# A change to a kernel

A Trainium2 kernel in Tile for eight cores. Each change is traced through the code before it is run; then its result is given, and at the end why.

## The inputs

From the reference program:

~~~python
D_MODEL = 1024
BATCH = 1
SEQ = 4096
DEPTH = 1
DEC_BATCH = 1
DEC_SEQ = 2048
PAST_LEN = 128
HEAD_DIM = 64
ATTN_HEADS = 8
ATTN_KV_HEADS = 2
ATTN_GROUP = ATTN_HEADS // ATTN_KV_HEADS
ATTN_WIDTH = ATTN_HEADS * HEAD_DIM
ATTN_KV_WIDTH = ATTN_KV_HEADS * HEAD_DIM
WINDOW = 128
BLOCK = 128
REL_BUCKETS = 32
REL_MAX_DIST = 128
DN_HEADS = 4
DN_KEY_DIM = 64
DN_VAL_DIM = 64
DN_QK_WIDTH = DN_HEADS * DN_KEY_DIM
DN_WIDTH = DN_HEADS * DN_VAL_DIM
DN_CONV = 5
DN_CONV_DIM = 2 * DN_QK_WIDTH + DN_WIDTH
DN_CHUNK = 64
MEM_TOKENS = 256
MEM_HEADS = 4
MEM_WIDTH = MEM_HEADS * HEAD_DIM
MIX_WIDTH = ATTN_WIDTH + DN_WIDTH + MEM_WIDTH
IN_SPLITS = (ATTN_WIDTH, ATTN_KV_WIDTH, ATTN_KV_WIDTH, ATTN_WIDTH,
             DN_QK_WIDTH, DN_QK_WIDTH, DN_WIDTH, DN_WIDTH, 2 * DN_HEADS, 2 * DN_HEADS,
             MEM_WIDTH, MEM_WIDTH)
IN_WIDTH = 2 * ATTN_WIDTH + 2 * ATTN_KV_WIDTH + 2 * DN_QK_WIDTH + 2 * DN_WIDTH + 4 * DN_HEADS + 2 * MEM_WIDTH
LN_EPS = 1e-5
~~~

The reference program's inputs, by name, type and shape, before any split over the cores:

~~~text
x_prompt: bfloat16 [1, 4096, 1024]
x_sample: bfloat16 [1, 2048, 1024]
mem_prompt: bfloat16 [1, 256, 1024]
mem_sample: bfloat16 [1, 256, 1024]
ln_in_g: bfloat16 [1024]
ln_in_b: bfloat16 [1024]
rel_bias: bfloat16 [32, 8]
w_in: bfloat16 [1, 1024, 2832]
attn_sink: bfloat16 [1, 8]
dn_conv: bfloat16 [1, 5, 768]
dn_A_log: bfloat16 [1, 2, 4]
dn_dt_bias: bfloat16 [1, 2, 4]
dn_norm_g: bfloat16 [1, 64]
w_mem_kv: bfloat16 [1, 1024, 512]
w_out: bfloat16 [1, 1024, 1024]
ln_g: bfloat16 [1, 1024]
ln_b: bfloat16 [1, 1024]
~~~

## The kernel

This version passes the check below. Parts that the changes do not touch are left out, as marked.

~~~python
from contextlib import ExitStack
import ml_dtypes
import numpy as np
import concourse.bass as bass
from concourse import mybir
from concourse.libnrt import PhysicalAddress, logical_to_physical_core_id
from concourse.kernels.custom_comms.operand import get_peer_info
from concourse.kernels.custom_comms.mesh import tile_mesh_allgather_device
BF = mybir.dt.bfloat16
F32 = mybir.dt.float32
ALU = mybir.AluOpType
ACTF = mybir.ActivationFunctionType
AX = mybir.AxisListType
GROUPS = [list(range(8))]
ALPHA = 2.0 ** 0.25
NEG = 29952.0
NT = 6
SEQ_TILES = ((0, 1, 2, 3), (4, 5))
def input_shard_spec():
    ax = ("core_a", "core_b", "hbm")
    return {
        "mem_prompt": (None, ax, None),
        "mem_sample": (None, ax, None),
    }
def _bucket(rel):
    n = abs(rel)
    if n < 8:
        b = n
    else:
        b = 8 + sum(n >= t for t in (12, 16, 23, 32, 46, 64, 91))
    return b + (16 if rel > 0 else 0)
class _Consts:
    def __init__(self):
        self.parts, self.at, self.n = [], {}, 0
    def add(self, name, a):
        a = np.asarray(a, np.float32)
        full = np.zeros((128, a.shape[1]), np.float32)
        full[: a.shape[0]] = a
        self.at[name] = (self.n, a.shape[1])
        self.parts.append(full)
        self.n += a.shape[1]
    def array(self):
        return np.concatenate(self.parts, 1).astype(ml_dtypes.bfloat16)
def _make_consts():
# ... lines 45 to 61 left out
        same = (a // (2 * s)) == (b // (2 * s))
# ... lines 63 to 65 left out
    c.add("eye16", np.tile(np.eye(16).reshape(1, 256), (128, 1)))
# ... lines 67 to 79 left out
    return c
def kernel(tc, ins, outs, dbg=None):
    nc = tc.nc
    es = ExitStack()
    with es:
        _body(nc, tc, ins, outs, es, dbg)
def _address(logical, arm):
    return PhysicalAddress.from_phys(logical_to_physical_core_id(logical, arm.node_id_4), node_id=arm.node_id_4)
def _merge(*gens):
    live = [[g, 0, n] for g, n in gens]
    while live:
        e = min(live, key=lambda e: e[1] / e[2])
        try:
            next(e[0])
            e[1] += 1
        except StopIteration:
            live.remove(e)
def _body(nc, tc, ins, outs, es, dbg):
    pid = nc.partition_id()
    V, A, G, T = nc.vector, nc.scalar, nc.gpsimd, nc.tensor
    def bc(ap, axis, n):
        u = ap.unsqueeze(axis)
        shape = list(u.shape)
        shape[axis] = n
        return u.broadcast_to(shape)
    def dump(name, ap):
        if dbg is not None:
            dbg(nc, name, ap)
    C = _make_consts()
# ... lines 109 to 118 left out
    per = es.enter_context(tc.sbuf_pool(name="per", bufs=1, side="left"))
    psa = es.enter_context(tc.psum_pool(name="psa", bufs=4))
    psb = es.enter_context(tc.psum_pool(name="psb", bufs=4))
    def ps(dt=F32, pool=psa):
        return pool.tile([128, 512 if dt == F32 else 1024], dt, name="ps", tag="ps")
    def pd(dt=F32):
        return ps(dt, psb)
    turn = [0]
    def evac(out, in_, scale=None, pat="AV"):
        turn[0] += 1
        if pat[turn[0] % len(pat)] == "V":
            if scale is None:
                V.tensor_copy(out, in_)
            else:
                V.tensor_scalar(out, in_, scale, None, ALU.mult)
        else:
            A.activation(out, in_, ACTF.Copy, scale=1.0 if scale is None else scale)
    nearly = C.at["onehot"][0]
    cst = per.tile([128, nearly], BF, name="cst")
    def K(name):
        o, n = C.at[name]
        if o >= nearly:
            return cst_early[:, o - nearly:o - nearly + n]
        return cst[:, o:o + n]
    ident = K("ident")
    nid = C.at["ones"][0]
    nc.sync.dma_start(out=cst[:, 0:nid], in_=consts_d[:, 0:nid])
    xT = per.tile([128, 8, 840], BF, name="xT")
    gb = per.tile([128, 2, 8], F32, name="gb")
    gb16 = per.tile([128, 2, 8], BF, name="gb16")
    tab = per.tile([128, 12], F32, name="tab")
    mhalf = per.tile([128, 64], F32, name="mhalf")
    V.memset(mhalf[:], -0.5)
    one = per.tile([128, 1], F32, name="one")
    V.memset(one[:], 1.0)
    pay = [per.tile([128, 2, 4, 64], BF, name=f"pay{i}") for i in range(2)]
    SI = per.tile([128, 8, 2, 64], BF, name="SI")
    oT = [per.tile([128, 2, 4, 128], BF, name=f"oT{t}") for t in range(NT)]
    ng = per.tile([128, 64], BF, name="ng")
    zs = [per.tile([128, 1024], BF, name=f"zs{t}") for t in range(NT)]
    mids = ExitStack()
    mid = mids.enter_context(tc.sbuf_pool(name="mid", bufs=1, side="left"))
    kE = (mid.tile([128, 2, 768], BF, name="kEp"), mid.tile([128, 2, 512], BF, name="kEs"))
    vE = (mid.tile([128, 6, 128], BF, name="vEp"), mid.tile([128, 4, 128], BF, name="vEs"))
    qT = mid.tile([128, 4, 768], BF, name="qT")
    mqT = mid.tile([128, 2, 768], BF, name="mqT")
    qkv = [mid.tile([128, 768], BF, name=f"qkv{t}") for t in range(NT)]
    kTm = [mid.tile([128, 2, 2, 256], BF, name=f"kTm{s}") for s in range(2)]
    vm = [mid.tile([128, 2, 2, 128], BF, name=f"vm{s}") for s in range(2)]
    for t in (*kE, *kTm):
        V.memset(t[:], 0.0)
    sk16 = mid.tile([128, 8], BF, name="sk16")
    sk = mid.tile([128, 2, 8], F32, name="sk")
    bias = mid.tile([128, 8, 384], BF, name="bias")
    edge = mid.tile([128, 2, 128], BF, name="edge")
    N48 = [128, NT, 8]
    def t48(name):
        return mid.tile(N48, F32, name=name)
    be = t48("be")
    g16 = mid.tile(N48, BF, name="g16")
    ce = mid.tile([128, 3, NT, 8], F32, name="ce")
    nb, nbg = t48("nb"), t48("nbg")
    gtp = mid.tile([128, NT, 2, 2], F32, name="gtp")
    def pow_mhalf(pool, dst, src, mul, eps, n, rows=128):
        tmp = pool.tile([128, n], F32, name="powt", tag="powt")
        G.tensor_scalar(tmp[0:rows], src, mul, eps, ALU.mult, ALU.add)
        G.tensor_tensor(dst, tmp[0:rows], mhalf[0:rows, 0:n], ALU.pow)
# ... lines 186 to 191 left out
    def wload(name, lo, hi, pool, eng):
        wk[name] = pool.tile([128, 8, hi - lo], BF, name="w_" + name)
        eng.dma_start(out=wk[name][:], in_=w2[:, :, lo:hi])
    def xload(t):
        x = xin.tile([128, 1024], BF, name="x", tag="x", bufs=7)
# ... lines 197 to 214 left out
    wm = proj.tile([128, 8, 512], BF, name="w_mem")
# ... lines 216 to 219 left out
    cst_early = proj.tile([128, C.n - nearly], BF, name="cst_early")
    nc.sync.dma_start(out=cst_early[:], in_=consts_d[:, nearly:])
    cw16 = proj.tile([128, 5, 6], BF, name="cw16")
    cw = proj.tile([128, 5, 6], F32, name="cw")
# ... lines 224 to 226 left out
    dtA16 = proj.tile([128, 2, 8], BF, name="dtA16")
# ... lines 228 to 231 left out
    rb = proj.tile([33, 8], BF, name="rb")
# ... lines 233 to 239 left out
    ya, mn, ab, ex, lg, bb = (proj.tile(N48, F32, name=n) for n in ("ya", "mn", "ab", "ex", "lg", "bb"))
    eA = proj.tile([128, 8], F32, name="eA")
    yab = proj.tile([128, NT, 16], F32, name="yab")
    dtA = proj.tile([128, 2, 8], F32, name="dtA")
    def norm(t, x):
        n = 128 if t < 6 else 72
        st = xin.tile([128, 2, 6], F32, name="st", tag="st")
        for h in range(2):
            V.bn_stats(st[0:n, h, :], x[0:n, h * 512:(h + 1) * 512])
        mv = xin.tile([128, 2], F32, name="mv", tag="mv")
        V.bn_aggr(mv[0:n], st[0:n])
        rs = xin.tile([128, 1], F32, name="rs", tag="rs")
        pow_mhalf(xin, rs[0:n], mv[0:n, 1:2], 1.0, 1e-5, 1, n)
        V.tensor_scalar(x[0:n], x[0:n], mv[0:n, 0:1], rs[0:n], ALU.subtract, ALU.mult)
        xs.append(x)
    def to_xT(tiles, base):
        for k in range(8):
            p = pd(BF) if k % 2 else ps(BF)
            w = 0
            for t in tiles:
                n = 128 if t < 6 else 72
                T.transpose(p[:, w:w + n], xs[t][0:n, k * 128:(k + 1) * 128], ident[0:n, 0:n])
                w += n
            if k % 2 == 0:
                V.tensor_scalar(xT[:, k, base:base + w], p[:, 0:w], gb[:, 0, k:k + 1], gb[:, 1, k:k + 1], ALU.mult, ALU.add)
            else:
                A.activation(xT[:, k, base:base + w], p[:, 0:w], ACTF.Identity, bias=gb[:, 1, k:k + 1], scale=gb[:, 0, k:k + 1])
# ... lines 267 to 272 left out
    RG = ((0, 512), (512, 256))
    def cproj(lhs, lo, n):
        p = ps()
        for k in range(8):
            T.matmul(p[:, 0:n], lhsT=lhs(k), rhs=xT[:, k, lo:lo + n], start=(k == 0), stop=(k == 7))
        return p
    mine = proj.tile([128, 1280], BF, name="mine")
    def kproj(g):
        lo, n = RG[g]
        p = cproj(lambda k: wk["kv"][:, k, 0:128], lo, n)
        for kv in range(2):
            h = slice(64 * kv, 64 * kv + 64)
            evac(kE[g][h, kv, 128:128 + n], p[h, 0:n])
        evac(mine[:, g * 256:g * 256 + 128], p[:, 0:128])
        evac(mine[:, g * 256 + 128:g * 256 + 256], p[:, n - 128:n])
    def vproj(t):
        p = ps()
        for k in range(8):
            T.matmul(p[:, 0:128], lhsT=xT[:, k, t * 128:(t + 1) * 128], rhs=wk["kv"][:, k, 128:256], start=(k == 0), stop=(k == 7))
        g, b = (0, t) if t < 4 else (1, t - 4)
        evac(vE[g][:, b + 1, :], p[:, 0:128])
        if b == 0:
            evac(mine[:, 512 + g * 256:512 + g * 256 + 128], p[:, 0:128])
        if t in (3, 5):
            evac(mine[:, 512 + g * 256 + 128:512 + g * 256 + 256], p[:, 0:128])
    hT = (proj.tile([128, 6, 516], BF, name="hTp"), proj.tile([128, 6, 260], BF, name="hTs"))
    def dproj(g):
        lo, n = RG[g]
        for j in range(6):
            p = cproj(lambda k: wk["dn"][:, k, j * 128:(j + 1) * 128], lo, n)
            evac(hT[g][:, j, 2:2 + n], p[:, 0:n])
# ... lines 304 to 308 left out
    diag = proj.tile([128, 6, 5, 128], BF, name="diag")
# ... lines 310 to 320 left out
    every = proj.tile([128, 8, 1280], BF, name="every")
# ... lines 322 to 325 left out
    for g, n in ((0, 512), (1, 256)):
# ... lines 327 to 332 left out
        for hp in range(2):
# ... lines 334 to 338 left out
            vmt[g, hp] = tmp = xin.tile([128, 256], BF, name="vmt", tag="vmt")
# ... lines 340 to 346 left out
        for side, at in ((0, 0), (1, n + 2)):
# ... lines 348 to 374 left out
    vb8 = proj.tile([8, 512], BF, name="vb8")
    V.tensor_copy(vb8[:], p[0:8, :])
    vd = nc.dram_tensor("bias_v", [8, 512], BF)
# ... lines 378 to 396 left out
    pv = p[:, 0:144].rearrange("p (a t d h) -> p a t d h", a=3, t=NT, d=2)
# ... lines 398 to 405 left out
    for par in range(2):
# ... lines 407 to 413 left out
        for hp in range(2):
# ... lines 415 to 421 left out
    dn = ds.enter_context(tc.sbuf_pool(name="dn", bufs=1, side="left"))
    drs = ExitStack()
    dr = drs.enter_context(tc.sbuf_pool(name="dr", bufs=2, side="left"))
    wqp = wB.tile([128, 8, 512], BF, name="w_qp")
    for k in range(8):
        G.tensor_copy(wqp[:, k, :].rearrange("p (t g e) -> p g t e", g=2, t=4), wk["q"][:, k, :].rearrange("p (g t e) -> p g t e", g=2, t=4))
    def rest_proj():
# ... lines 429 to 435 left out
        for g, (lo, n) in enumerate(RG):
            for tt in range(4):
                p = cproj(lambda k: wqp[:, k, tt * 128:(tt + 1) * 128], lo, n)
                evac(qT[:, tt, lo:lo + n], p[:, 0:n], scale=-0.125, pat="A")
                yield
            for j in range(2):
                p = cproj(lambda k: wk["mq"][:, k, j * 128:(j + 1) * 128], lo, n)
                evac(mqT[:, j, lo:lo + n], p[:, 0:n], scale=0.125, pat="A")
                yield
    def six(shape, name):
        four = [dn.tile(shape, BF, name=f"{name}{t}") for t in range(4)]
        return four + four[2:4]
    R = six([128, 2, 4, 128], "R")
    QKD = six([128, 2, 4, 128], "QKD")
    KG = six([128, 8, 128], "KG")
    kd = six([128, 2, 256], "kd")
    vb = [qkv[t][:, 0:512].rearrange("p (d c) -> p d c", d=2) for t in range(NT)]
    kTz = [dn.tile([128, 4, 128], BF, name=f"kTz{i}") for i in range(2)]
    for i in range(2):
        G.memset(kTz[i][:], 0.0)
    KRs = {}
    def b4(ap):
        return bc(ap, 1, 4)
    def prep(t):
        sq = dr.tile([128, 512], BF, name="sq", tag="sq", bufs=1)
        V.tensor_tensor(sq[:], qkv[t][:, 0:512], qkv[t][:, 0:512], ALU.mult)
        ss = dr.tile([128, 8], F32, name="ss", tag="ss")
        V.tensor_reduce(ss[:], sq[:].rearrange("p (h e) -> p h e", h=8), AX.X, ALU.add)
        rn = dr.tile([128, 8], F32, name="rn", tag="rn")
        pow_mhalf(dr, rn[:], ss[:], 1.0, 1e-6, 8)
        V.tensor_scalar(rn[:, 0:4], rn[:, 0:4], 0.125, None, ALU.mult)
        qk = dr.tile([128, 512], BF, name="qk", tag="qk")
        V.tensor_tensor(qk[:].rearrange("p (h e) -> p h e", h=8), qkv[t][:, 0:512].rearrange("p (h e) -> p h e", h=8), bc(rn[:], 2, 64), ALU.mult)
        kk = bc(qk[:, 256:512].rearrange("p (h e) -> p h e", h=4), 1, 2)
        qq = bc(qk[:, 0:256].rearrange("p (h e) -> p h e", h=4), 1, 2)
        vv = bc(qkv[t][:, 512:768].rearrange("p (h e) -> p h e", h=4), 1, 2)
        def scaled(dst, src_, co, eng=G):
            eng.tensor_tensor(dst.rearrange("p d (h e) -> p d h e", h=4), src_, bc(co.rearrange("p (d h) -> p d h", d=2), 3, 64), ALU.mult)
        kb = dr.tile([128, 2, 256], BF, name="kb", tag="kb")
        kbg = dr.tile([128, 2, 256], BF, name="kbg", tag="kbg", bufs=1)
        qg = dr.tile([128, 2, 256], BF, name="qg", tag="qg")
        scaled(kb[:], kk, nb[:, t])
        scaled(kbg[:], kk, nbg[:, t])
        scaled(qg[:], qq, ce[:, 0, t])
        scaled(kd[t][:], kk, ce[:, 1, t], V)
        scaled(vb[t], vv, be[:, t], V)
        yield
        KR = dr.tile([128, 2, 3, 128], BF, name="KR", tag="KR")
        p = pd(BF)
        i = 0
        for hp in range(2):
            hs = slice(hp * 128, hp * 128 + 128)
            for s_ in (kb[:, 0, hs], kb[:, 1, hs], qk[:, hs]):
                T.transpose(p[:, i * 128:(i + 1) * 128], s_, ident)
                i += 1
        for hp in range(2):
            T.transpose(p[:, i * 128:(i + 1) * 128], qk[:, 256 + hp * 128:256 + hp * 128 + 128], ident)
            i += 1
        evac(KR[:].rearrange("p a b c -> p (a b c)"), p[:, 0:768])
        kz = kTz[t % 2]
        for par in range(2):
            h = slice(64 * par, 64 * par + 64)
            evac(kz[h].rearrange("p (hp par) c -> p hp par c", par=2)[:, :, par, :], p[h, 768:1024].rearrange("p (hp c) -> p hp c", hp=2))
        p = pd(BF)
        i = 0
        for srcs in (kbg, qg):
            for d in range(2):
                for hp in range(2):
                    T.transpose(p[:, i * 128:(i + 1) * 128], srcs[:, d, hp * 128:hp * 128 + 128], ident)
                    i += 1
        evac(KG[t][:].rearrange("p a c -> p (a c)"), p[:, 0:1024])
        yield
        D = dr.tile([128, 4, 2, 128], BF, name="D", tag="D")
        for d, (inc, strict, neg) in enumerate((("le", "gt", "negf"), ("ge", "lt", "negb"))):
            rhsG = dr.tile([128, 4, 128], BF, name="rhsG", tag="rhsG")
            G.tensor_tensor(rhsG[:], b4(K(inc)), bc(g16[:, t, d * 4:d * 4 + 4], 2, 128), ALU.mult)
            p = pd()
            T.matmul(p[:], lhsT=K(strict), rhs=rhsG[:], start=True, stop=False)
            T.matmul(p[:], lhsT=ident, rhs=b4(K(neg)), start=False, stop=True)
            A.activation(D[:, :, d, :], p[:].rearrange("p (h c) -> p h c", h=4), ACTF.Exp)
        KRs[t] = (KR, D, kz)
        yield
    def prep_all(ts):
        for t in ts:
            yield from prep(t)
    _merge((rest_proj(), 30), (prep_all((4, 5)), 6))
    pb.close()
    wop = es.enter_context(tc.sbuf_pool(name="wop", bufs=1, side="right"))
    wo = wop.tile([128, 8, 1024], BF, name="wo")
    nc.sync.dma_start(out=wo[:], in_=ins["w_out"][0].rearrange("(k p) c -> p k c", p=128))
    dr2 = ds.enter_context(tc.sbuf_pool(name="dr2", bufs=2, side="right"))
    nz = [nc.dram_tensor(f"nz{i}", [8, 129, 128], BF) for i in range(12)]
    for z in nz:
        nc.sync.dma_start(out=z[:, :, :].rearrange("m r c -> (m r) c"), in_=zero_d[:, :])
    ed = [nc.dram_tensor(f"ed{t}", [8, 129, 128], BF) for t in range(NT)]
    def diag_ap(h):
        return bass.AP(h[:, :, :].tensor, 0, [[16 * 128 + 16, 64], [128, 16], [1, 16]])
    def full_ap(h):
        return h[:, 0:128, :].rearrange("m r c -> r m c")
    hand = {}
    def wave1(ts):
        for t in ts:
            if t not in KRs:
                yield from prep(t)
        E, Mf = {}, {}
        blk = dr2.tile([128, 16, 16], BF, name="blk", tag="blk")
        for i, t in enumerate(ts):
            KR, D, kz = KRs[t]
            E[t] = dr2.tile([128, 8, 128], BF, name="E", tag="E", bufs=4)
            Mf[t] = dr2.tile([128, 4, 128], BF, name="Mf", tag="Mf", bufs=4)
            for h in range(4):
                p = pd()
                T.matmul(p[:, 0:384], lhsT=kz[:, h, :], rhs=KR[:, h // 2].rearrange("p a c -> p (a c)"), start=True, stop=True)
                V.tensor_tensor(Mf[t][:, h, :], p[:, 0:128], D[:, h, 0, :], ALU.mult)
                V.tensor_tensor(E[t][:, 4 + h, :], p[:, 128:256], D[:, h, 1, :], ALU.mult)
                V.tensor_tensor(QKD[t][:, :, h, :], bc(p[:, 256:384], 1, 2), D[:, h], ALU.mult)
                yield
            p = pd(BF)
            for h in range(4):
                T.transpose(p[:, h * 128:(h + 1) * 128], Mf[t][:, h, :], ident)
            evac(E[t][:, 0:4, :].rearrange("p h c -> p (h c)"), p[:, 0:512], pat="A")
            nc.sync.dma_start(out=full_ap(ed[t]), in_=E[t][:])
            nc.sync.dma_start(out=blk[64 * i:64 * i + 64], in_=diag_ap(ed[t]))
            yield
        Wb = dr2.tile([128, 16, 16], F32, name="Wb", tag="Wb", bufs=1)
        V.tensor_copy(Wb[:].rearrange("p a b -> p (a b)"), K("eye16"))
        for r in range(1, 16):
            prod = dr2.tile([128, 16, 16], F32, name="prod", tag="prod", bufs=1)
            V.tensor_tensor(prod[:, 0:r, 0:r], bc(blk[:, r, 0:r], 1, r), Wb[:, 0:r, 0:r].rearrange("p l c -> p c l"), ALU.mult)
            V.tensor_reduce(Wb[:, r, 0:r], prod[:, 0:r, 0:r], AX.X, ALU.add)
            if r % 4 == 3:
                yield
        w1 = dr2.tile([128, 16, 16], BF, name="w1", tag="w1", bufs=1)
        w2_ = dr2.tile([128, 16, 16], BF, name="w2_", tag="w2_", bufs=1)
        V.tensor_copy(w1[:], Wb[:])
        V.tensor_copy(w2_[:], Wb[:].rearrange("p a b -> p b a"))
        WA, WB = {}, {}
        for i, t in enumerate(ts):
            h = slice(64 * i, 64 * i + 64)
            nc.sync.dma_start(out=diag_ap(nz[2 * t]), in_=w1[h])
            nc.sync.dma_start(out=diag_ap(nz[2 * t + 1]), in_=w2_[h])
            WA[t] = dr2.tile([128, 8, 128], BF, name="WA", tag="WA", bufs=2)
            WB[t] = dr2.tile([128, 8, 128], BF, name="WB", tag="WB", bufs=2)
            nc.sync.dma_start(out=WA[t][:], in_=full_ap(nz[2 * t]))
            nc.sync.dma_start(out=WB[t][:], in_=full_ap(nz[2 * t + 1]))
        yield
        hand[ts] = E, Mf, WA, WB
    def wave2(ts):
        E, Mf, WA, WB = hand[ts]
        cur = {}
        for t in ts:
            cur[t, 0] = (WB[t][:, 0:4], WA[t][:, 0:4], Mf[t][:])
            cur[t, 1] = (WA[t][:, 4:8], WB[t][:, 4:8], E[t][:, 4:8])
        for s in range(4, 7):
            zt = {}
            for t in ts:
                for d, lev in enumerate(("lev_f", "lev_b")):
                    mask = K(lev).rearrange("p (s c) -> p s c", s=3)[:, s - 4]
                    Rc, Qc, M = cur[t, d]
                    Mm = dr2.tile([128, 4, 128], BF, name="Mm", tag="Mm", bufs=4)
                    G.tensor_tensor(Mm[:], M, b4(mask), ALU.mult)
                    p = pd()
                    for h in range(4):
                        T.matmul(p[:, h * 128:(h + 1) * 128], lhsT=Mm[:, h, :], rhs=Qc[:, h, :], start=True, stop=True)
                    zt[t, d] = dr2.tile([128, 4, 128], BF, name="Zt", tag="Zt", bufs=4)
                    V.tensor_tensor(zt[t, d][:], p[:].rearrange("p (h c) -> p h c", h=4), b4(ident), ALU.add)
                    yield
            for t in ts:
                for d in range(2):
                    Rc, Qc, M = cur[t, d]
                    Zt = zt[t, d]
                    p = pd()
                    for h in range(4):
                        T.matmul(p[:, h * 128:(h + 1) * 128], lhsT=Zt[:, h, :], rhs=Rc[:, h, :], start=True, stop=True)
                    if s < 6:
                        p2 = pd()
                        for h in range(4):
                            T.matmul(p2[:, h * 128:(h + 1) * 128], lhsT=Rc[:, h, :], rhs=Zt[:, h, :], start=True, stop=True)
                        evac(Rc.rearrange("p h c -> p (h c)"), p[:], pat="A")
                        evac(Qc.rearrange("p h c -> p (h c)"), p2[:], pat="AAAV")
                    else:
                        evac(R[t][:, d].rearrange("p h c -> p (h c)"), p[:], pat="AAV")
                    yield
    states = {}
    for sq_ in range(2):
        for d in range(2):
            pair = [dn.tile([128, 2, 256], BF, name=f"S{sq_}{d}{i}") for i in range(2)]
            for x in pair:
                V.tensor_copy(x[:], bc(K("state0"), 1, 2))
            states[sq_, d] = pair
    def scan_step(sq_, d, step):
        tl = SEQ_TILES[sq_]
        t = tl[step] if d == 0 else tl[-1 - step]
        So, Sn = states[sq_, d][step % 2], states[sq_, d][1 - step % 2]
        p = pd()
        for hp in range(2):
            T.matmul(p[:, hp * 256 + 64:hp * 256 + 192], lhsT=ident, rhs=vb[t][:, d, hp * 128:hp * 128 + 128], start=True, stop=False, skip_group_check=True)
            T.matmul(p[:, hp * 256:hp * 256 + 256], lhsT=KG[t][:, d * 2 + hp, :], rhs=So[:, hp, :], start=False, stop=True, skip_group_check=True)
        Y = dr2.tile([128, 4, 128], BF, name="Y", tag="Y")
        evac(Y[:].rearrange("p h c -> p (h c)"), p[:], pat="AAV")
        yield
        p = pd()
        for h in range(4):
            T.matmul(p[:, h * 128:(h + 1) * 128], lhsT=R[t][:, d, h, :], rhs=Y[:, h, :], start=True, stop=True)
        vn = dr2.tile([128, 4, 128], BF, name="vn", tag="vn")
        evac(vn[:].rearrange("p h c -> p (h c)"), p[:], pat="AAV")
        yield
        p = pd()
        for hp in range(2):
            T.matmul(p[:, hp * 256:hp * 256 + 256], lhsT=kd[t][:, d, hp * 128:hp * 128 + 128], rhs=vn[:, hp * 2:hp * 2 + 2, :], start=True, stop=True)
        for hp in range(2):
            for par in range(2):
                h = slice(64 * par, 64 * par + 64)
                V.scalar_tensor_tensor(Sn[h, hp, par * 128:par * 128 + 128], So[h, hp, par * 128:par * 128 + 128], gtp[h, t, d, hp:hp + 1],
                                       p[h, hp * 256 + par * 128:hp * 256 + par * 128 + 128], ALU.mult, ALU.add)
        p = pd()
        for h in range(4):
            hp, par = h // 2, h % 2
            T.matmul(p[:, h * 128:(h + 1) * 128], lhsT=So[:, hp, par * 128:par * 128 + 128], rhs=KG[t][:, 4 + d * 2 + hp, :], start=True, stop=False)
            T.matmul(p[:, h * 128:(h + 1) * 128], lhsT=vn[:, h, :], rhs=QKD[t][:, d, h, :], start=False, stop=True)
        evac(oT[t][:, d].rearrange("p h c -> p (h c)"), p[:], pat="AAV")
        yield
    def final_state(sq_):
        for d in range(2):
            Sf = states[sq_, d][len(SEQ_TILES[sq_]) % 2]
            p = pd(BF)
            for hp in range(2):
                for par in range(2):
                    i = hp * 2 + par
                    T.transpose(p[:, i * 128:(i + 1) * 128], Sf[:, hp, par * 128:par * 128 + 128], ident)
            m0 = d * 2
            pv = p[:, 0:512].rearrange("p (hp c) -> p hp c", hp=2)
            to = pay[sq_]
            V.tensor_copy(to[0:64, 0, m0:m0 + 2, :], pv[0:64, :, 0:64])
            V.tensor_copy(to[64:128, 0, m0:m0 + 2, :], pv[64:128, :, 192:256])
            V.tensor_copy(to[0:64, 1, m0:m0 + 2, :], Sf[0:64, :, 64:128])
            V.tensor_copy(to[64:128, 1, m0:m0 + 2, :], Sf[64:128, :, 128:192])
        yield
    def lockstep(*gens):
        gens = list(gens)
        while gens:
            for g in list(gens):
                try:
                    next(g)
                except StopIteration:
                    gens.remove(g)
                yield
    def chain_of(*gens):
        for g in gens:
            yield from g
    def exchange(sq_, pool):
        ev = pool.tile([128, 8, 2, 4, 64], BF, name="ev")
        ATz = pool.tile([128, 8, 4, 128], BF, name="ATz")
        Sin = pool.tile([128, 8, 4, 64], BF, name="Sin")
        V.memset(ATz[:], 0.0)
        V.memset(Sin[:, 0], 0.0)
        tile_mesh_allgather_device(tc, ev[:].rearrange("p r a m e -> p r (a m e)"), pay[sq_][:].rearrange("p a m e -> p (a m e)"),
                                   "R P F -> S P R F", replica_groups=GROUPS)
        return ev, ATz, Sin
    def prefix(sq_, ev, ATz, Sin):
        for par in range(2):
            h = slice(64 * par, 64 * par + 64)
            V.tensor_copy(ATz[h, :, :, par * 64:par * 64 + 64], ev[h, :, 0, :, :])
        V.tensor_copy(SI[:, sq_ * 4:sq_ * 4 + 4].rearrange("p m a e -> p m (a e)"), bc(K("si"), 1, 4))
        yield
        for s in range(7):
            for d in range(2):
                r = s if d == 0 else 7 - s
                p = pd()
                for hp in range(2):
                    m = d * 2 + hp
                    T.matmul(p[:, hp * 64:hp * 64 + 64], lhsT=ident, rhs=ev[:, r, 1, m, :], start=True, stop=False)
                    T.matmul(p[:, hp * 64:hp * 64 + 64], lhsT=ATz[:, r, m, :], rhs=Sin[:, s, m, :], start=False, stop=True)
                evac(Sin[:, s + 1, d * 2:d * 2 + 2].rearrange("p m e -> p (m e)"), p[:, 0:128], pat="VA"[d])
            yield
        for d in range(2):
            idx = pid if d == 0 else 7 - pid
            for par in range(2):
                h = slice(64 * par, 64 * par + 64)
                m = sq_ * 4 + d * 2
                V.tensor_copy(SI[h, m:m + 2, par, :], Sin[h, bass.ds(idx, 1), d * 2:d * 2 + 2, :].squeeze(1))
        yield
    def fin1(t, fin):
        g = 0 if t < 4 else 1
        po = psb.tile([128, 512], F32, name="po", tag="ps")
        for h in range(4):
            for d in range(2):
                T.matmul(po[:, h * 64:h * 64 + 64], lhsT=oT[t][:, d, h, :], rhs=SI[:, g * 4 + d * 2 + h // 2, h % 2, :], start=(d == 0), stop=(d == 1))
        sq = fin.tile([128, 256], F32, name="sqo", tag="sqo")
        A.activation(sq[:], po[:, 0:256], ACTF.Square)
        ss = fin.tile([128, 4], F32, name="sso", tag="sso")
        V.tensor_reduce(ss[:], sq[:].rearrange("p (h e) -> p h e", h=4), AX.X, ALU.add)
        rn = fin.tile([128, 4], F32, name="rno", tag="rno")
        pow_mhalf(fin, rn[:], ss[:], 1.0 / 64, 1e-6, 4)
        z = zs[t][:, 512:768]
        z3 = z.rearrange("p (h e) -> p h e", h=4)
        V.tensor_tensor(z3, z3, bc(ng[:], 1, 4), ALU.mult)
        V.tensor_tensor(z3, z3, bc(rn[:], 2, 64), ALU.mult)
        V.tensor_tensor(z, po[:, 0:256], z, ALU.mult)
    st8 = {}
    def fin2(t, fin, bank):
        tok = slice(t * 128, t * 128 + 128)
        p = pd(BF)
        for k in range(2):
            T.transpose(p[:, k * 128:(k + 1) * 128], zs[t][:, 512 + k * 128:640 + k * 128], ident)
        mT = fin.tile([128, 2, 128], BF, name="mT2", tag="mT2")
        A.activation(mT[:].rearrange("p k c -> p (k c)"), p[:, 0:256], ACTF.Copy, scale=1.0 / ALPHA)
        y = [bank(), bank()]
        for n in range(2):
            T.matmul(y[n][:], lhsT=ident, rhs=xT[:, n * 4:n * 4 + 4, tok], start=True, stop=False)
            for k in range(2):
                T.matmul(y[n][:], lhsT=mT[:, k, :], rhs=wo[:, 4 + k, n * 512:(n + 1) * 512], start=False, stop=(k == 1))
        st8[t] = y
    def fin3(t, fin, lng):
        y = st8[t]
        st = fin.tile([128, 2, 6], F32, name="st2", tag="st2")
        for n in range(2):
            V.bn_stats(st[:, n, :], y[n][:])
        mv = fin.tile([128, 2], F32, name="mv2", tag="mv2")
        V.bn_aggr(mv[:], st[:])
        rs = fin.tile([128, 1], F32, name="rs2", tag="rs2")
        pow_mhalf(fin, rs[:], mv[:, 1:2], 1.0, 1e-5 / ALPHA ** 2, 1)
        nmr = fin.tile([128, 1], F32, name="nmr", tag="nmr")
        V.scalar_tensor_tensor(nmr[:], mv[:, 0:1], -1.0, rs[:], ALU.mult, ALU.mult)
        yo = zs[t][:]
        for n in range(2):
            A.activation(yo[:, n * 512:(n + 1) * 512], y[n][:], ACTF.Identity, bias=nmr[:], scale=rs[:])
        V.tensor_tensor(yo, yo, lng[:, 0, :], ALU.mult)
        V.tensor_tensor(yo, yo, lng[:, 1, :], ALU.add)
    def gains(pool):
        lng = pool.tile([128, 2, 1024], BF, name="lng", bufs=1)
        nc.sync.dma_start(out=lng[:, 0, :], in_=ins["ln_g"][0].partition_broadcast(128))
        nc.sync.dma_start(out=lng[:, 1, :], in_=ins["ln_b"][0].partition_broadcast(128))
        return lng
    early = ExitStack()
    def sample_end():
        drs.close()
        with tc.sbuf_pool(name="xs", bufs=1, side="left") as pool:
            got = exchange(1, pool)
            for _ in range(6):
                yield
            yield from prefix(1, *got)
        fe = early.enter_context(tc.sbuf_pool(name="fe", bufs=2, side="left"))
        lng = gains(fe)
        for t in (4, 5):
            while t not in attended:
                yield
            fin1(t, fe)
            yield
            fin2(t, fe, pd)
            fin3(t, fe, lng)
            yield
    attended = set()
    def dn_all():
        yield from wave1((4, 5))
        yield from lockstep(wave2((4, 5)), wave1((0, 1)))
        yield from lockstep(wave2((0, 1)),
                            chain_of(lockstep(chain_of(scan_step(1, 0, 0), scan_step(1, 0, 1)),
                                              chain_of(scan_step(1, 1, 0), scan_step(1, 1, 1))),
                                     final_state(1), wave1((2, 3))))
        yield from lockstep(chain_of(wave2((2, 3)),
                                     lockstep(chain_of(*(scan_step(0, 1, i) for i in range(4))),
                                              chain_of(scan_step(0, 0, 2), scan_step(0, 0, 3))),
                                     final_state(0)),
                            chain_of(scan_step(0, 0, 0), scan_step(0, 0, 1)),
                            sample_end())
    def attend(t):
        g, b = (0, t) if t < 4 else (1, t - 4)
        nblk = 4 if g == 0 else 2
        tok = slice(t * 128, t * 128 + 128)
        nm = atp.tile([128, 12], F32, name="nm", tag="nm")
        rsum = atp.tile([128, 12], F32, name="rsum", tag="rsum")
        prs, pTs, pos = {}, {}, {}
        def scores(i):
            p = ps()
            if i < 8:
                kv, tt = i // 4, i % 4
                if b == 0:
                    T.matmul(p[:, 0:128], lhsT=K("ones"), rhs=edge[:, 0, :], start=True, stop=False, skip_group_check=True)
                elif b == nblk - 1:
                    T.matmul(p[:, 256:384], lhsT=K("ones"), rhs=edge[:, 1, :], start=True, stop=False, skip_group_check=True)
                T.matmul(p[:, 0:384], lhsT=qT[:, tt, tok], rhs=kE[g][:, kv, b * 128:b * 128 + 384], start=b not in (0, nblk - 1), stop=True, skip_group_check=True)
                sneg = atp.tile([128, 384], F32, name="sneg", tag="sneg")
                V.tensor_tensor_reduce(out=sneg[:], in0=p[:, 0:384], in1=bias[:, i, :], scale=1.0, scalar=sk[:, 1, i:i + 1],
                                       op0=ALU.add, op1=ALU.min, accum_out=nm[:, i:i + 1])
                pr = atp.tile([128, 512], BF, name="pr", tag="pr", bufs=3)
                A.activation(pr[:, 0:384], sneg[:], ACTF.Exp, bias=nm[:, i:i + 1], scale=-1.0, accum_out=rsum[:, i:i + 1])
            else:
# ... lines 824 to 827 left out
                pr = atp.tile([128, 512], BF, name="pr", tag="pr", bufs=3)
# ... lines 829 to 832 left out
        def flips(i):
            n = 3 if i < 8 else 4
            pt = ps(BF)
            for c in range(n):
                T.transpose(pt[:, c * 128:(c + 1) * 128], prs[i][:, c * 128:(c + 1) * 128], ident)
            pTs[i] = atp.tile([128, 4, 128], BF, name="pT", tag="pT", bufs=3)
            evac(pTs[i][:, 0:n].rearrange("p a c -> p (a c)"), pt[:, 0:n * 128], pat="AV")
        def values(i):
            pT = pTs[i]
            if i in (0, 8):
                pos[i // 8] = psa.tile([128, 512], F32, name="po", tag="ps")
            po = pos[i // 8]
            if i < 8:
                kv = i // 4
                for c in range(3):
                    T.matmul(po[:, i * 64:i * 64 + 64], lhsT=pT[:, c, :], rhs=vE[g][:, b + c, kv * 64:kv * 64 + 64], start=(c == 0), stop=(c == 2))
            else:
                hp = i - 8
                for a in range(2):
                    hd = hp * 2 + a
                    for c in range(2):
                        T.matmul(po[:, hd * 64:hd * 64 + 64], lhsT=pT[:, a * 2 + c, :], rhs=vm[g][:, c, hp, a * 64:a * 64 + 64], start=(c == 0), stop=(c == 1))
            if i == 7:
                es_ = atp.tile([128, 8], F32, name="es_", tag="es_")
                V.tensor_tensor(es_[:], sk[:, 0, :], nm[:, 0:8], ALU.add)
                A.activation(es_[:], es_[:], ACTF.Exp)
                V.tensor_tensor(rsum[:, 0:8], rsum[:, 0:8], es_[:], ALU.add)
            if i in (7, 9):
                n, at, h0 = (8, 0, 0) if i == 7 else (4, 768, 8)
                z = zs[t][:, at:at + n * 64]
                V.reciprocal(rsum[:, h0:h0 + n], rsum[:, h0:h0 + n])
                z3 = z.rearrange("p (h e) -> p h e", h=n)
                V.tensor_tensor(z3, z3, bc(rsum[:, h0:h0 + n], 2, 64), ALU.mult)
                V.tensor_tensor(z, po[:, 0:n * 64], z, ALU.mult)
        for i in range(12):
            if i < 10:
# ... lines 869 to 873 left out
            if i >= 2:
                values(i - 2)
                yield
        p = ps(BF)
        KS = (0, 1, 2, 3, 6, 7)
        for i, k in enumerate(KS):
            T.transpose(p[:, i * 128:(i + 1) * 128], zs[t][:, k * 128:(k + 1) * 128], ident)
        mT = atp.tile([128, 6, 128], BF, name="mT", tag="mT", bufs=1)
        A.activation(mT[:].rearrange("p k c -> p (k c)"), p[:, 0:768], ACTF.Copy, scale=1.0 / ALPHA)
        yield
        for n in range(2):
            y = {n: ps()}
            for k in range(4):
                T.matmul(y[n][:, k * 128:(k + 1) * 128], lhsT=xT[:, n * 4 + k, tok], rhs=ident, start=(k == 0), stop=False, skip_group_check=True)
            for i, k in enumerate(KS):
                T.matmul(y[n][:], lhsT=mT[:, i, :], rhs=wo[:, k, n * 512:(n + 1) * 512], start=False, stop=(i == 5), skip_group_check=True)
            evac(xT[:, n * 4:n * 4 + 4, tok], y[n][:].rearrange("p (k c) -> p k c", k=4), pat="A")
            yield
    def attend_all():
        for t in (4, 5, 0, 1, 2, 3):
            yield from attend(t)
            attended.add(t)
    filler = attend_all()
    def feed(dn_steps, att_steps):
        def limited():
            for _ in range(att_steps):
                if next(filler, 1) is not None:
                    return
                yield
        _merge((dn_all(), dn_steps), (limited(), att_steps))
    feed(170, 150)
    early.close()
    ds.close()
    yp, ysm = outs
    stage = {t: nc.dram_tensor(f"stage{t}", [8, 128, 1024], BF) for t in (4, 5)}
    def send(cc, t, sem, entry=None):
        b = t if t < 4 else t - 4
        dst = (yp if t < 4 else ysm)[0].rearrange("(r b p) c -> b r p c", r=8, p=128)[b]
        yo = zs[t][:]
        for arm in tc.SwitchCoreId([mybir.EngineType.Pool, mybir.EngineType.SP], n=128):
            rank = arm.logical % 8
            first = arm.logical - rank
            home = _address(first, arm)
            land = ally[t][:, rank, :] if t < 4 else stage[t][rank]
            if rank:
                cc.remote_dma(land, yo, remote_sem=sem, pid=home.pnc, routing_id=home.rid,
                              dma_engine_mask=get_peer_info(arm.pa, home).peer_dma_mask)
            else:
                if entry:
                    cc.wait_entry_barrier(synchronizes=entry)
                total = sum(bin(get_peer_info(_address(first + r, arm), home).peer_dma_mask).count("1") for r in range(1, 8))
                nc.sync.dma_start(out=dst[0], in_=yo)
                if t < 4:
                    cc.wait_inc(sem, total, acquire=[ally[t][:, 1:8, :]])
                    nc.sync.dma_start(out=dst[1:8].rearrange("r p c -> p r c"), in_=ally[t][:, 1:8, :])
                else:
                    cc.wait_inc(sem, total, acquire=[stage[t][:, :, :]])
                    nc.sync.dma_start(out=dst[1:8], in_=stage[t][1:8, :, :])
    gxs = ExitStack()
    gx = gxs.enter_context(tc.sbuf_pool(name="gx", bufs=1, side="right"))
    ally = [gx.tile([128, 8, 1024], BF, name=f"ally{t}", bufs=1) for t in range(2)]
    xps = ExitStack()
    got = exchange(0, xps.enter_context(tc.sbuf_pool(name="xp", bufs=1, side="right")))
    shared = [a[:, :, :] for a in stage.values()]
    with tc.collective(replica_groups=GROUPS, shared_outs=shared, sems=2, alternate_barrier_sems=True) as cc:
        send(cc, 4, cc.sems[0], shared)
        send(cc, 5, cc.sems[1])
    for _ in filler:
        pass
    for _ in prefix(0, *got):
        pass
    xps.close()
    mids.close()
    fin = es.enter_context(tc.sbuf_pool(name="fin", bufs=2, side="left"))
    lng = gains(fin)
    ally += [fin.tile([128, 8, 1024], BF, name=f"ally{t}", bufs=1) for t in (2, 3)]
    shared = [a[:] for a in ally]
    with tc.collective(replica_groups=GROUPS, shared_outs=shared, sems=4) as cc:
        for t in range(4 + 2):
            if t < 4:
                fin1(t, fin)
            if 1 <= t <= 4:
                fin2(t - 1, fin, ps)
            if t >= 2:
                fin3(t - 2, fin, lng)
                send(cc, t - 2, cc.sems[t - 2], shared if t == 2 else None)
    gxs.close()
~~~

## The check

Each version is built for the chip and then run in the instruction-level simulator with its race detector on. The run must end, and the outputs must be finite and agree with the reference within bounds. A version can fail by a data race, a semaphore race, a deadlock, NaN or inf, wrong values, a read of memory that it has not written, or a refusal by the build. The simulator fills memory that was never written with NaN and refuses most reads of bytes that still belong to an earlier tile. Tile gives a tile its slot at its first write; tiles of one tag take their slots in the order in which the code first writes them, while other ready work may be reordered; a deadlock over slots is found when the kernel is built.

## Change 1, to the kernel above

~~~diff
--- before.py
+++ after.py
@@ -147,6 +147,10 @@
     gb = per.tile([128, 2, 8], F32, name="gb")
     gb16 = per.tile([128, 2, 8], BF, name="gb16")
     tab = per.tile([128, 12], F32, name="tab")
+    scr = per.tile([128, 1], F32, name="scr")
+    eps = per.tile([128, 2], F32, name="eps")
+    V.memset(eps[:, 0:1], 1e-6)
+    V.memset(eps[:, 1:2], 1e-5 / ALPHA ** 2)
     mhalf = per.tile([128, 64], F32, name="mhalf")
     V.memset(mhalf[:], -0.5)
     one = per.tile([128, 1], F32, name="one")
@@ -532,11 +536,8 @@
         return bass.AP(h[:, :, :].tensor, 0, [[16 * 128 + 16, 64], [128, 16], [1, 16]])
     def full_ap(h):
         return h[:, 0:128, :].rearrange("m r c -> r m c")
-    hand = {}
+    hand, half = {}, {}
     def wave1(ts):
-        for t in ts:
-            if t not in KRs:
-                yield from prep(t)
         E, Mf = {}, {}
         blk = dr2.tile([128, 16, 16], BF, name="blk", tag="blk")
         for i, t in enumerate(ts):
@@ -557,6 +558,9 @@
             nc.sync.dma_start(out=full_ap(ed[t]), in_=E[t][:])
             nc.sync.dma_start(out=blk[64 * i:64 * i + 64], in_=diag_ap(ed[t]))
             yield
+        half[ts] = E, Mf, blk
+    def wave1b(ts):
+        E, Mf, blk = half[ts]
         Wb = dr2.tile([128, 16, 16], F32, name="Wb", tag="Wb", bufs=1)
         V.tensor_copy(Wb[:].rearrange("p a b -> p (a b)"), K("eye16"))
         for r in range(1, 16):
@@ -595,10 +599,15 @@
                     Mm = dr2.tile([128, 4, 128], BF, name="Mm", tag="Mm", bufs=4)
                     G.tensor_tensor(Mm[:], M, b4(mask), ALU.mult)
                     p = pd()
+                    if d:
+                        T.matmul(p[:], lhsT=ident, rhs=b4(ident), start=True, stop=False, skip_group_check=True)
                     for h in range(4):
-                        T.matmul(p[:, h * 128:(h + 1) * 128], lhsT=Mm[:, h, :], rhs=Qc[:, h, :], start=True, stop=True)
+                        T.matmul(p[:, h * 128:(h + 1) * 128], lhsT=Mm[:, h, :], rhs=Qc[:, h, :], start=not d, stop=True, skip_group_check=True)
                     zt[t, d] = dr2.tile([128, 4, 128], BF, name="Zt", tag="Zt", bufs=4)
-                    V.tensor_tensor(zt[t, d][:], p[:].rearrange("p (h c) -> p h c", h=4), b4(ident), ALU.add)
+                    if d:
+                        A.activation(zt[t, d][:].rearrange("p h c -> p (h c)"), p[:], ACTF.Copy)
+                    else:
+                        V.tensor_tensor(zt[t, d][:], p[:].rearrange("p (h c) -> p h c", h=4), b4(ident), ALU.add)
                     yield
             for t in ts:
                 for d in range(2):
@@ -619,9 +628,8 @@
     states = {}
     for sq_ in range(2):
         for d in range(2):
-            pair = [dn.tile([128, 2, 256], BF, name=f"S{sq_}{d}{i}") for i in range(2)]
-            for x in pair:
-                V.tensor_copy(x[:], bc(K("state0"), 1, 2))
+            pair = [dn.tile([128, 2, 128], BF, name=f"S{sq_}{d}{i}") for i in range(2)]
+            G.tensor_copy(pair[0][:], bc(ident, 1, 2))
             states[sq_, d] = pair
     def scan_step(sq_, d, step):
         tl = SEQ_TILES[sq_]
@@ -630,7 +638,10 @@
         p = pd()
         for hp in range(2):
             T.matmul(p[:, hp * 256 + 64:hp * 256 + 192], lhsT=ident, rhs=vb[t][:, d, hp * 128:hp * 128 + 128], start=True, stop=False, skip_group_check=True)
-            T.matmul(p[:, hp * 256:hp * 256 + 256], lhsT=KG[t][:, d * 2 + hp, :], rhs=So[:, hp, :], start=False, stop=True, skip_group_check=True)
+            for par in range(2):
+                h = slice(64 * par, 64 * par + 64)
+                c = (hp * 2 + par) * 128
+                T.matmul(p[:, c:c + 128], lhsT=KG[t][h, d * 2 + hp, :], rhs=So[h, hp, :], start=False, stop=True, skip_group_check=True)
         Y = dr2.tile([128, 4, 128], BF, name="Y", tag="Y")
         evac(Y[:].rearrange("p h c -> p (h c)"), p[:], pat="AAV")
         yield
@@ -641,17 +652,16 @@
         evac(vn[:].rearrange("p h c -> p (h c)"), p[:], pat="AAV")
         yield
         p = pd()
+        for i in range(4):
+            hp, par = i // 2, i % 2
+            T.matmul(p[64 * par:64 * par + 64, hp * 128:hp * 128 + 128], lhsT=kd[t][:, d, i * 64:i * 64 + 64], rhs=vn[:, i, :], start=True, stop=True)
         for hp in range(2):
-            T.matmul(p[:, hp * 256:hp * 256 + 256], lhsT=kd[t][:, d, hp * 128:hp * 128 + 128], rhs=vn[:, hp * 2:hp * 2 + 2, :], start=True, stop=True)
-        for hp in range(2):
-            for par in range(2):
-                h = slice(64 * par, 64 * par + 64)
-                V.scalar_tensor_tensor(Sn[h, hp, par * 128:par * 128 + 128], So[h, hp, par * 128:par * 128 + 128], gtp[h, t, d, hp:hp + 1],
-                                       p[h, hp * 256 + par * 128:hp * 256 + par * 128 + 128], ALU.mult, ALU.add)
+            V.scalar_tensor_tensor(Sn[:, hp, :], So[:, hp, :], gtp[:, t, d, hp:hp + 1], p[:, hp * 128:hp * 128 + 128], ALU.mult, ALU.add)
         p = pd()
         for h in range(4):
             hp, par = h // 2, h % 2
-            T.matmul(p[:, h * 128:(h + 1) * 128], lhsT=So[:, hp, par * 128:par * 128 + 128], rhs=KG[t][:, 4 + d * 2 + hp, :], start=True, stop=False)
+            hs = slice(64 * par, 64 * par + 64)
+            T.matmul(p[:, h * 128:(h + 1) * 128], lhsT=So[hs, hp, :], rhs=KG[t][hs, 4 + d * 2 + hp, :], start=True, stop=False)
             T.matmul(p[:, h * 128:(h + 1) * 128], lhsT=vn[:, h, :], rhs=QKD[t][:, d, h, :], start=False, stop=True)
         evac(oT[t][:, d].rearrange("p h c -> p (h c)"), p[:], pat="AAV")
         yield
@@ -660,16 +670,14 @@
             Sf = states[sq_, d][len(SEQ_TILES[sq_]) % 2]
             p = pd(BF)
             for hp in range(2):
-                for par in range(2):
-                    i = hp * 2 + par
-                    T.transpose(p[:, i * 128:(i + 1) * 128], Sf[:, hp, par * 128:par * 128 + 128], ident)
+                T.transpose(p[:, hp * 128:(hp + 1) * 128], Sf[:, hp, :], ident)
             m0 = d * 2
-            pv = p[:, 0:512].rearrange("p (hp c) -> p hp c", hp=2)
+            pv = p[:, 0:256].rearrange("p (hp c) -> p hp c", hp=2)
             to = pay[sq_]
             V.tensor_copy(to[0:64, 0, m0:m0 + 2, :], pv[0:64, :, 0:64])
-            V.tensor_copy(to[64:128, 0, m0:m0 + 2, :], pv[64:128, :, 192:256])
+            V.tensor_copy(to[64:128, 0, m0:m0 + 2, :], pv[64:128, :, 64:128])
             V.tensor_copy(to[0:64, 1, m0:m0 + 2, :], Sf[0:64, :, 64:128])
-            V.tensor_copy(to[64:128, 1, m0:m0 + 2, :], Sf[64:128, :, 128:192])
+            V.tensor_copy(to[64:128, 1, m0:m0 + 2, :], Sf[64:128, :, 0:64])
         yield
     def lockstep(*gens):
         gens = list(gens)
@@ -687,8 +695,8 @@
         ev = pool.tile([128, 8, 2, 4, 64], BF, name="ev")
         ATz = pool.tile([128, 8, 4, 128], BF, name="ATz")
         Sin = pool.tile([128, 8, 4, 64], BF, name="Sin")
-        V.memset(ATz[:], 0.0)
-        V.memset(Sin[:, 0], 0.0)
+        G.memset(ATz[:], 0.0)
+        G.memset(Sin[:, 0], 0.0)
         tile_mesh_allgather_device(tc, ev[:].rearrange("p r a m e -> p r (a m e)"), pay[sq_][:].rearrange("p a m e -> p (a m e)"),
                                    "R P F -> S P R F", replica_groups=GROUPS)
         return ev, ATz, Sin
@@ -707,6 +715,8 @@
                     T.matmul(p[:, hp * 64:hp * 64 + 64], lhsT=ident, rhs=ev[:, r, 1, m, :], start=True, stop=False)
                     T.matmul(p[:, hp * 64:hp * 64 + 64], lhsT=ATz[:, r, m, :], rhs=Sin[:, s, m, :], start=False, stop=True)
                 evac(Sin[:, s + 1, d * 2:d * 2 + 2].rearrange("p m e -> p (m e)"), p[:, 0:128], pat="VA"[d])
+            if s == 3 and sq_ == 0:
+                A.activation(scr[:], Sin[:, 3, 0, 0:1], ACTF.Sqrt, bias=eps[:, 0:1], scale=0.0)
             yield
         for d in range(2):
             idx = pid if d == 0 else 7 - pid
@@ -726,10 +736,13 @@
         ss = fin.tile([128, 4], F32, name="sso", tag="sso")
         V.tensor_reduce(ss[:], sq[:].rearrange("p (h e) -> p h e", h=4), AX.X, ALU.add)
         rn = fin.tile([128, 4], F32, name="rno", tag="rno")
-        pow_mhalf(fin, rn[:], ss[:], 1.0 / 64, 1e-6, 4)
+        if t < 4:
+            A.activation(rn[:], ss[:], ACTF.Sqrt, bias=eps[:, 0:1], scale=1.0 / 64)
+            V.reciprocal(rn[:], rn[:])
+        else:
+            pow_mhalf(fin, rn[:], ss[:], 1.0 / 64, 1e-6, 4)
         z = zs[t][:, 512:768]
         z3 = z.rearrange("p (h e) -> p h e", h=4)
-        V.tensor_tensor(z3, z3, bc(ng[:], 1, 4), ALU.mult)
         V.tensor_tensor(z3, z3, bc(rn[:], 2, 64), ALU.mult)
         V.tensor_tensor(z, po[:, 0:256], z, ALU.mult)
     st8 = {}
@@ -754,7 +767,11 @@
         mv = fin.tile([128, 2], F32, name="mv2", tag="mv2")
         V.bn_aggr(mv[:], st[:])
         rs = fin.tile([128, 1], F32, name="rs2", tag="rs2")
-        pow_mhalf(fin, rs[:], mv[:, 1:2], 1.0, 1e-5 / ALPHA ** 2, 1)
+        if t < 4:
+            A.activation(rs[:], mv[:, 1:2], ACTF.Sqrt, bias=eps[:, 1:2])
+            V.reciprocal(rs[:], rs[:])
+        else:
+            pow_mhalf(fin, rs[:], mv[:, 1:2], 1.0, 1e-5 / ALPHA ** 2, 1)
         nmr = fin.tile([128, 1], F32, name="nmr", tag="nmr")
         V.scalar_tensor_tensor(nmr[:], mv[:, 0:1], -1.0, rs[:], ALU.mult, ALU.mult)
         yo = zs[t][:]
@@ -788,17 +805,25 @@
     attended = set()
     def dn_all():
         yield from wave1((4, 5))
-        yield from lockstep(wave2((4, 5)), wave1((0, 1)))
+        yield from prep_all((0, 1))
+        yield from wave1b((4, 5))
+        yield from lockstep(wave2((4, 5)), chain_of(wave1((0, 1)), wave1b((0, 1))))
         yield from lockstep(wave2((0, 1)),
                             chain_of(lockstep(chain_of(scan_step(1, 0, 0), scan_step(1, 0, 1)),
                                               chain_of(scan_step(1, 1, 0), scan_step(1, 1, 1))),
-                                     final_state(1), wave1((2, 3))))
-        yield from lockstep(chain_of(wave2((2, 3)),
+                                     final_state(1), prep_all((2, 3)), wave1((2, 3))))
+        yield from lockstep(chain_of(iter(range(6)), wave1b((2, 3)), wave2((2, 3)),
                                      lockstep(chain_of(*(scan_step(0, 1, i) for i in range(4))),
                                               chain_of(scan_step(0, 0, 2), scan_step(0, 0, 3))),
                                      final_state(0)),
                             chain_of(scan_step(0, 0, 0), scan_step(0, 0, 1)),
                             sample_end())
+    def urgent(gen, k):
+        while True:
+            with tc.high_priority(offset=k):
+                if next(gen, gen) is gen:
+                    return
+            yield
     def attend(t):
         g, b = (0, t) if t < 4 else (1, t - 4)
         nblk = 4 if g == 0 else 2
@@ -862,7 +887,7 @@
                 z = zs[t][:, at:at + n * 64]
                 V.reciprocal(rsum[:, h0:h0 + n], rsum[:, h0:h0 + n])
                 z3 = z.rearrange("p (h e) -> p h e", h=n)
-                V.tensor_tensor(z3, z3, bc(rsum[:, h0:h0 + n], 2, 64), ALU.mult)
+                G.tensor_tensor(z3, z3, bc(rsum[:, h0:h0 + n], 2, 64), ALU.mult)
                 V.tensor_tensor(z, po[:, 0:n * 64], z, ALU.mult)
         for i in range(12):
             if i < 10:
@@ -874,6 +899,8 @@
             if i >= 2:
                 values(i - 2)
                 yield
+        zd = zs[t][:, 512:768].rearrange("p (h e) -> p h e", h=4)
+        G.tensor_tensor(zd, zd, bc(ng[:], 1, 4), ALU.mult)
         p = ps(BF)
         KS = (0, 1, 2, 3, 6, 7)
         for i, k in enumerate(KS):
@@ -900,7 +927,7 @@
                 if next(filler, 1) is not None:
                     return
                 yield
-        _merge((dn_all(), dn_steps), (limited(), att_steps))
+        _merge((urgent(dn_all(), 500), dn_steps), (limited(), att_steps))
     feed(170, 150)
     early.close()
     ds.close()
@@ -940,7 +967,7 @@
         send(cc, 5, cc.sems[1])
     for _ in filler:
         pass
-    for _ in prefix(0, *got):
+    for _ in urgent(prefix(0, *got), 500):
         pass
     xps.close()
     mids.close()
@@ -949,12 +976,13 @@
     ally += [fin.tile([128, 8, 1024], BF, name=f"ally{t}", bufs=1) for t in (2, 3)]
     shared = [a[:] for a in ally]
     with tc.collective(replica_groups=GROUPS, shared_outs=shared, sems=4) as cc:
-        for t in range(4 + 2):
-            if t < 4:
-                fin1(t, fin)
-            if 1 <= t <= 4:
-                fin2(t - 1, fin, ps)
-            if t >= 2:
-                fin3(t - 2, fin, lng)
-                send(cc, t - 2, cc.sems[t - 2], shared if t == 2 else None)
+        fin1(0, fin)
+        fin2(0, fin, ps)
+        for t in range(4):
+            if t < 3:
+                fin1(t + 1, fin)
+            fin3(t, fin, lng)
+            send(cc, t, cc.sems[t], shared if t == 0 else None)
+            if t < 3:
+                fin2(t + 1, fin, ps)
     gxs.close()
~~~

### Trace

1. Inventory, in diff order.
 - `scr` [128,1] and `eps` [128,2] F32 in `per`; two memsets.
 - `hand, half`; `prep` leaves `wave1`; `wave1b` takes `E, Mf, blk` from `half`.
 - `wave2`: for d=1, identity by matmul into the bank and an ACT copy.
 - States [128,2,256] become [128,2,128], only `pair[0]` filled, from `ident`.
 - `scan_step`: KG products cut to 64 contraction rows; state update into 64-partition outputs; output product cut to 64 rows.
 - `final_state`: one transpose per hp, new columns.
 - `exchange` memsets on G; a `Sqrt` in `prefix`.
 - `fin1`, `fin3`: `Sqrt` and reciprocal for t<4; the `ng` product moves to `attend`.
 - `dn_all` reordered, `urgent` added, one multiply moved to G, `feed` and `prefix` wrapped, final loop reordered.

2. `eps`, `scr`: both columns of `eps` are memset before use; `pow_mhalf`'s parameter of that name shadows it only locally. `scr` is written and never read. The warm-up reads `Sin[:, 3, 0, 0:1]` at s=3; trip s=2 wrote `Sin[:, 3]` on all partitions, both d. Scale 0 with bias 1e-6 is finite. Growth is 12 bytes before padding, while eight state tiles shrink by 512 bytes each.

3. Is `blk` still held when reused? The tag has two slots: (4,5), (0,1), then (2,3). The third is first written in the third stage; `wave1b((4,5))` read the first before that. E and Mf have four slots: tiles 4,5,0,1, then 2,3, after `wave2((4,5))` ended. KR and D have two: `prep_all((0,1))` follows `wave1((4,5))`, their last reader.

4. WA, WB have two slots. `wave1b((0,1))` writes WA[0] while `wave2((4,5))` still reads WA[4]; can this cycle? `wave1((0,1))` gives 10 yields and `wave1b` some three before the loads, of 24 in `wave2`. Those loads wait on SP for the rest of `wave2((4,5))`, which has no SP DMA and needs nothing of `wave1b((0,1))`. Nothing waits back, so no cycle. For (2,3), `wave1b` follows `wave2((0,1))` entirely.

5. Aliases R, QKD, KG, kd: index 4 is index 2. `prep_all((2,3))` comes after both scans of sequence 1 and `final_state(1)`, in one chain. `drs.close()` runs in the last stage, whose `wave1b((2,3))` touches only `dr2`, `cst` and DRAM. `iter(range(6))` yields integers, and `next(gen, gen) is gen` holds only at exhaustion.

6. `wave2`, d=1: the identity matmul with `start=True` covers p[:,0:512] and sets every bit; four `start=False` matmuls at 0, 128, 256, 384 add to it. This equals the former addition of `b4(ident)`. For d=0, `start=not d` is True; each later start clears bits, not data, and those columns are finished.

7. State layout. Formerly V landed at `hp*256+64`, width 128: par 0 is [A|S] at 0:128, par 1 is [S|A] at 128:256. Folded, rows 0:64 start with identity at columns 0:64, rows 64:128 at 64:128, which is `ident`. `state0` itself is in left-out `_make_consts`, but the readout fixes this layout. Is `pair[1]` read unwritten? `V.scalar_tensor_tensor(Sn[:, hp, :], ...)` fills both hp on 128 rows before it becomes `So`. `final_state` takes A of par 1 from transposed rows 64:128, columns 64:128, and S from columns 0:64: consistent.

8. Update: outputs at p[0:64] and p[64:128], columns hp*128, contraction over 128 tokens. These are column tiles 0 and 64; the Trainium skill's PSUM page allows different column tiles in one bank on disjoint partitions. The two hp in one quadrant are single finished groups. All of p[:,0:256] is written before V reads it.

9. First group of `scan_step`, hp=0. The ident matmul writes 64:192 with 128 rows. Then par=0: `lhsT=KG[t][h, d * 2 + hp, :], rhs=So[h, hp, :]`, partitions 0:64, to `p[:, 0:128]`. Next par=1: partitions 64:128, to `p[:, 128:256]`. Bits: 0:64 overwrites, 64:192 adds, 192:256 overwrites; hp=1 repeats at 256:512. The numbers are right.

10. Does anything keep those two apart? Their row groups are disjoint (rows 0-63, rows 64-127), and both write 128 partitions of the single 2 KiB bank of `p`. The skill's TensorE page says matmuls with distinct row groups run concurrently, starting about 4 ns apart. Its PSUM page says different row tiles may not access one bank at the same time, that software must synchronise them, and that such writes raise the collision at four or more fp32 columns per matmul; here there are 128. Both are on TensorE, so only queue order stands between them, and they complete in order but overlap. No full-height matmul lies between par 0 and par 1. The prior version contracted all 128 rows against zero-padded `So`, so it had one row tile. The suspicion stays open and meets no closing line.

11. Output group: `So[hs, hp, :]` with 64 rows, then `vn[:, h, :]` with 128 rows, alternating. Each half-height matmul is followed by a full-height one, which shares its rows, so adjacent pairs are not disjoint.

12. `ng`: in `attend` it multiplies zs columns 512:768 once per t before `fin1`; `attended` gates 4 and 5, and draining `filler` gates the rest. KS omits 4 and 5. G's operands (`zd`, `ng`, `rsum`) are all SBUF; the PSUM product stays on V.

13. `Sqrt(ss/64+1e-6)` then reciprocal equals the power; `fin3` likewise with its own eps column. The PSUM tiles `y` of `fin2(t+1)` come after `fin3(t)`, two of psa's four slots. Sends keep order 0..3, entry barrier at 0, so increments match waits.

14. Weighing: arithmetic, slots, aliases and gather hold. A fault left is in every `scan_step`: two adjacent row-tile matmuls into one PSUM bank, with nothing but queue order between them. It should occur on every schedule that keeps the pair adjacent, and be reported as a PSUM bank conflict at the first scan. The doubt is whether the detector counts row tiles of the same engine. The forecast is a data race.

Verdict before the run: it fails with a data race (chance of passing: 36 in 100).

### Result

The version failed with a data race.

~~~text
concourse.bass_interp.WorkerRaceCondition: Worker process crashed during simulation: 1 (exit code 1), 2 (exit code 1), 3 (exit code 1), 4 (exit code 1), 5 (exit code 1), 6 (exit code 1), 7 (exit code 1), 8 (exit code 1)
Worker 1 raised bass_rust.PsumBankConflict: PSUM bank conflict (core 0): PE WRITE(ps_2535) and the earlier PE WRITE(ps_2535) both use PSUM bank 5, partitions 0-31, and nothing orders them: the earlier instruction is PE instruction #2626 and engine PE is only synchronized with PE instructions through #2602. PSUM collision: two Tensor Engine matmuls from different row tiles (stationary operands at SBUF partitions 0 and 64, tiling mode 64x128) write the same PSUM bank quadrant (partitions 0-127 and 0-127) without ordering. The PE array runs different row tiles of one tiling mode concurrently; on  [cut]
Prior Instruction I-2537 :  PE Matmult out=[dt.float32@ps_2535_set:[[512, 128], [1, 128]]] in=[dt.bfloat16@S100_1587_set:[[256, 64], [1, 128]], dt.bfloat16@KG2_1140_set:[[1024, 64], [1, 128]]] start_tensor_calc=False stop_tensor_calc=True tile_size=(64, 128) tile_position=(0, 0) ldweights=False  layer=timed_kernel
Current Instruction I-2538 :  PE Matmult out=[dt.float32@ps_2535_set+128:[[512, 128], [1, 128]]] in=[dt.bfloat16@S100_1587_set+16384:[[256, 64], [1, 128]], dt.bfloat16@KG2_1140_set+65536:[[1024, 64], [1, 128]]] start_tensor_calc=False stop_tensor_calc=True tile_size=(64, 128) tile_position=(64, 0) ldweights=False  layer=timed_kernel
Prior Instruction Traceback:
File "kernel.py", line 85, in kernel
_body(nc, tc, ins, outs, es, dbg)
File "kernel.py", line 931, in _body
feed(170, 150)
File "kernel.py", line 930, in feed
_merge((urgent(dn_all(), 500), dn_steps), (limited(), att_steps))
~~~

## Trying a fix

Steps 9 and 10 found it: `S100` and `KG2` are hp=0 of the first scan of sequence 1, the two writes of `ps_2535` are its columns 0:128 and 128:256, at tile positions (0, 0) and (64, 0). The message is cut after "on". The patch gives each half-height row tile its own bank, in step 11's group too.

~~~diff
--- before.py
+++ after.py
@@ -636,13 +636,16 @@
         t = tl[step] if d == 0 else tl[-1 - step]
         So, Sn = states[sq_, d][step % 2], states[sq_, d][1 - step % 2]
-        p = pd()
+        pq = [pd(), pd()]
         for hp in range(2):
-            T.matmul(p[:, hp * 256 + 64:hp * 256 + 192], lhsT=ident, rhs=vb[t][:, d, hp * 128:hp * 128 + 128], start=True, stop=False, skip_group_check=True)
             for par in range(2):
                 h = slice(64 * par, 64 * par + 64)
-                c = (hp * 2 + par) * 128
-                T.matmul(p[:, c:c + 128], lhsT=KG[t][h, d * 2 + hp, :], rhs=So[h, hp, :], start=False, stop=True, skip_group_check=True)
+                c = hp * 128
+                s0 = c + 64 * (1 - par)
+                v0 = c + 64 * par
+                T.matmul(pq[par][:, s0:s0 + 64], lhsT=ident, rhs=vb[t][:, d, v0:v0 + 64], start=True, stop=False, skip_group_check=True)
+                T.matmul(pq[par][:, c:c + 128], lhsT=KG[t][h, d * 2 + hp, :], rhs=So[h, hp, :], start=False, stop=True, skip_group_check=True)
         Y = dr2.tile([128, 4, 128], BF, name="Y", tag="Y")
-        evac(Y[:].rearrange("p h c -> p (h c)"), p[:], pat="AAV")
+        for par in range(2):
+            evac(Y[:].rearrange("p (hp par) c -> p hp par c", par=2)[:, :, par, :], pq[par][:, 0:256].rearrange("p (hp c) -> p hp c", hp=2), pat="AAV")
         yield
         p = pd()
@@ -658,11 +661,12 @@
         for hp in range(2):
             V.scalar_tensor_tensor(Sn[:, hp, :], So[:, hp, :], gtp[:, t, d, hp:hp + 1], p[:, hp * 128:hp * 128 + 128], ALU.mult, ALU.add)
-        p = pd()
+        pq = [pd(), pd()]
         for h in range(4):
             hp, par = h // 2, h % 2
             hs = slice(64 * par, 64 * par + 64)
-            T.matmul(p[:, h * 128:(h + 1) * 128], lhsT=So[hs, hp, :], rhs=KG[t][hs, 4 + d * 2 + hp, :], start=True, stop=False)
-            T.matmul(p[:, h * 128:(h + 1) * 128], lhsT=vn[:, h, :], rhs=QKD[t][:, d, h, :], start=False, stop=True)
-        evac(oT[t][:, d].rearrange("p h c -> p (h c)"), p[:], pat="AAV")
+            T.matmul(pq[par][:, hp * 128:(hp + 1) * 128], lhsT=So[hs, hp, :], rhs=KG[t][hs, 4 + d * 2 + hp, :], start=True, stop=False)
+            T.matmul(pq[par][:, hp * 128:(hp + 1) * 128], lhsT=vn[:, h, :], rhs=QKD[t][:, d, h, :], start=False, stop=True)
+        for par in range(2):
+            evac(oT[t][:, d].rearrange("p (hp par) c -> p hp par c", par=2)[:, :, par, :], pq[par][:, 0:256].rearrange("p (hp c) -> p hp c", hp=2), pat="AAV")
         yield
     def final_state(sq_):
~~~

Rows 0:64 and 64:128 now write separate live PSUM tiles, so they cannot meet in one bank. The column layout keeps [A|S] for par 0 and [S|A] for par 1. Each group holds two of psb's four slots and frees them before its yield, so no slot cycle should arise. The remaining risks are a detector that also counts full-height against half-height matmuls, and a fault after the first scan that this one hid. A pass is more likely than not. Chance of passing: 78 in 100.

The patched version passed the check.

The pass confirms the cause and the half-height layout of the states. The patch cures the fault: half-height products of different row tiles now write different banks. In the `KG` group it also puts a full-height identity matmul between the `par` 0 and `par` 1 products, and no run tested the two differences apart. It gives up the single evacuation, which becomes two in each changed group, and the KG group issues four identity matmuls for two. The output group's split was not tested alone, and no run showed that it was needed. The patched version was not run on a chip.

## Why change 1 failed

The deciding rule is on the Trainium skill's PSUM page and in the message: two matmuls from different row tiles of one tiling mode that write one bank quadrant need ordering, and PE queue order is not enough. Disjoint columns of the bank do not help. Before the change the full-height contraction protected these lines, since it left one row tile. A chip would be harmed: the PSUM page measured error 1004 at four or more fp32 columns per matmul, and here there are 128 (not run).

The trace in hindsight. Step 10 decided it, and it holds.

Step 4 is false in "some three before the loads": `if r % 4 == 3` yields at r = 3, 7, 11 and 15, so four; 10 + 4 = 14 still lies inside the 24 yields of `wave2`, and its conclusion stands.

The result settles step 14's doubt: the detector does count row tiles of the same engine. It leaves step 11 open, because the failing run stopped earlier and the patched version also splits that group. Step 7 took the layout of `state0` from the readout, its definition in `_make_consts` being left out; the patched version keeps the states filled from `ident` and its values agree with the reference.

To carry over. When a full-height matmul is split by contraction rows to skip zero padding, check whether matmuls whose contraction rows start at different partitions, with nothing that orders them, write the same PSUM bank and quadrants; disjoint columns and TensorE queue order do not separate row tiles of one tiling mode.
